# A change to a kernel

A Trainium2 kernel in Tile for eight cores. Each change is traced through the code before it is run; then its result is given, and at the end why.

## The inputs

From the reference program:

~~~python
D_MODEL = 2048
BATCH = 1
SEQ = 256
DEPTH = 1
CTX_LEN = 256
GRID_W = 64
RW_HEAD = 64
RW_WIDTH = D_MODEL // 2
RW_HEADS = RW_WIDTH // RW_HEAD
DECAY_LORA = 64
AAA_LORA = 64
CONV_W = 3
GN_EPS = 64e-5
MLA_HEADS = 8
QK_NOPE = 128
QK_ROPE = 64
QK_DIM = QK_NOPE + QK_ROPE
V_HEAD = 128
MLA_WIDTH = MLA_HEADS * V_HEAD
Q_LORA = 512
KV_LORA = 256
ROPE_BASE = 10000.0
Q_BLOCK = 128
EPS = 1e-6
IN_WIDTHS = (3 * RW_WIDTH,
             RW_WIDTH,
             2 * DECAY_LORA,
             2 * AAA_LORA,
             Q_LORA,
             KV_LORA,
             QK_ROPE,
             MLA_WIDTH,
             2 * D_MODEL)
IN_WIDTH = sum(IN_WIDTHS)
kernel_name = "hybrid_rwkv7_mla_prefix_dit_block"
f32 = jnp.float32
_drawn_inputs = setup_float32
def setup_float32(seed: int = 0) -> dict:
    key = jax.random.key(0)
    ks = iter(jax.random.split(key, 32))
    nrm = lambda shape, s: jax.random.normal(next(ks), shape, f32) * s
    D = D_MODEL
    conv_centre = jnp.array([0.0, 1.0, 0.0], f32)[None, :, None]
    return {
        "x": nrm((BATCH, SEQ, D), 1.0),
        "c": nrm((BATCH, D), 1.0),
        "ctx": nrm((BATCH, CTX_LEN, D), 1.0),
        "c_ctx": nrm((D,), 1.0),
        "norm_w": 1.0 + nrm((DEPTH, D), 0.05),
        "w_mod": nrm((DEPTH, D, 3 * D), 0.5 * D ** -0.5),
        "b_mod": nrm((DEPTH, 3 * D), 0.01),
        "w_in": nrm((DEPTH, D, IN_WIDTH), D ** -0.5),
        "conv_rkv": conv_centre + nrm((DEPTH, CONV_W, 3 * RW_WIDTH), 0.2),
        "w0": jax.random.uniform(next(ks), (DEPTH, 2, RW_WIDTH), f32, -4.0, 1.0),
        "w_decay_up": nrm((DEPTH, 2, DECAY_LORA, RW_WIDTH), 0.1 * DECAY_LORA ** -0.5),
        "a0": nrm((DEPTH, 2, RW_WIDTH), 0.5),
        "w_a_up": nrm((DEPTH, 2, AAA_LORA, RW_WIDTH), 0.5 * AAA_LORA ** -0.5),
        "k_k": 0.85 + nrm((DEPTH, RW_WIDTH), 0.05),
        "k_a": 1.0 + nrm((DEPTH, RW_WIDTH), 0.05),
        "r_k": nrm((DEPTH, RW_HEADS, RW_HEAD), 0.1),
        "ln_x_w": 1.0 + nrm((DEPTH, RW_WIDTH), 0.05),
        "ln_x_b": nrm((DEPTH, RW_WIDTH), 0.01),
        "q_norm_w": 1.0 + nrm((DEPTH, Q_LORA), 0.05),
        "w_uq": nrm((DEPTH, Q_LORA, MLA_HEADS * QK_DIM), Q_LORA ** -0.5),
        "kv_norm_w": 1.0 + nrm((DEPTH, KV_LORA), 0.05),
        "w_ukv": nrm((DEPTH, KV_LORA, MLA_HEADS * (QK_NOPE + V_HEAD)), KV_LORA ** -0.5),
        "q_gain": 1.0 + nrm((DEPTH, QK_DIM), 0.05),
        "k_gain": 1.0 + nrm((DEPTH, QK_DIM), 0.05),
        "w_branch_rwkv": nrm((DEPTH, RW_WIDTH, D), RW_WIDTH ** -0.5),
        "w_branch_mla": nrm((DEPTH, MLA_WIDTH, D), MLA_WIDTH ** -0.5),
        "w_out": nrm((DEPTH, D, D), D ** -0.5),
    }
def setup_float32(seed=0):
    import zlib
    import numpy as np
    out = dict(_drawn_inputs(seed))
    spreads = {}
    factors = {'c_ctx': 2.721,
     'norm_w': 3.056,
     'b_mod': 6.903,
     'w_decay_up': 64.0,
     'k_k': 200.0,
     'k_a': 5.99,
     'ln_x_w': 189.801,
     'ln_x_b': 200.0,
     'q_norm_w': 33.243,
     'w_uq': 6.361,
     'kv_norm_w': 34.882,
     'q_gain': 34.015,
     'k_gain': 34.458}
    for name, (base, spread) in spreads.items():
        noise = np.random.default_rng([zlib.crc32(name.encode()), seed]).standard_normal(out[name].shape)
        drawn = base * np.exp(spread * noise) if base else spread * noise
        out[name] = __import__('jax').numpy.asarray(drawn.astype(out[name].dtype))
    for name, factor in factors.items():
        out[name] = (out[name] * factor).astype(out[name].dtype)
    return out
def setup_inputs():
    return {k: jnp.asarray(v).astype(jnp.bfloat16) for k, v in setup_float32(0).items()}
~~~

## The kernel

This version passes the check below. Parts that the changes do not touch are left out, as marked.

~~~python
import numpy as np
import ml_dtypes
import concourse.bass as bass
import concourse.tile as tile
from concourse import mybir
ALL = ("core_a", "core_b", "hbm")
DUMP = None
def input_shard_spec():
    return {
        "w0": (None, None, ALL),
        "w_decay_up": (None, None, None, ALL),
        "a0": (None, None, ALL),
# ... lines 13 to 37 left out
    bf = np.concatenate([c.astype(np.float32) for c in cols], 1).astype(ml_dtypes.bfloat16)
# ... lines 39 to 55 left out
def kernel(tc, ins, outs):
    nc = tc.nc
    bf = mybir.dt.bfloat16
# ... lines 59 to 61 left out
    OP = mybir.AluOpType
    V, A, G, T = nc.vector, nc.scalar, nc.gpsimd, nc.tensor
# ... lines 64 to 91 left out
    def after(inst, other, sync=True):
        tc.add_manual_dep(
            inst.ins, other.ins.name,
            mybir.DependencyInfo(
                mybir.DependencyClass.Sync if sync else mybir.DependencyClass.NoSync, mybir.DependencyReason.DATA
            ),
            reason="order",
        )
    cpool = tc.tile_pool(name="const", bufs=1)
    wpool = tc.tile_pool(name="wts", bufs=1)
    mpool = tc.tile_pool(name="main", bufs=1)
    pspool = tc.tile_pool(name="ps", bufs=1, space=bass.MemoryType.PSUM)
    ET = mybir.EngineType
    manual = tc.manual_schedule(engines={ET.PE, ET.DVE, ET.Activation})
    with cpool as cp, wpool as wp, mpool as mp, pspool as pp, manual:
        def ps(shape, dt=f32, tag="rw"):
            return pp.tile(shape, dt, tag=tag, bufs={"rw": 2, "rd": 2, "pj": 2, "ml": 2}[tag], name=tag)
# ... lines 109 to 112 left out
        A.dma_start(out=rowsA[0:16, :], in_=ins["c"][0].rearrange("(r f) -> r f", f=128))
        A.dma_start(out=rowsA[16:32, :], in_=ins["c_ctx"][:].rearrange("(r f) -> r f", f=128))
        cb = cp.tile([128, cb_np.shape[1]], bf, name="cb")
        cbt = nc.inline_tensor(cb_np, name="cbt")
        A.dma_start(out=cb[:], in_=cbt[:, :])
        cf = cp.tile([128, 128], f32, name="cf")
        A.dma_start(out=cf[:], in_=nc.inline_tensor(cf_np, name="cft")[:, :])
        identf = cf[:]
        ident, LE, LT, GE, GT, HB = [cb[:, i * 128:(i + 1) * 128] for i in range(6)]
        Ipk, I64, B2 = cb[:, 768:800], cb[:, 800:864], cb[:, 864:866]
        ONES = cb[:, 866:867]
        HC, B264 = cb[:, 868:996], cb[:, 996:998]
        early = tc.tile_pool(name="early", bufs=1)
# ... lines 126 to 145 left out
        G.dma_start(out=rowsN[9:25, :], in_=ins["norm_w"][0].rearrange("(r f) -> r f", f=128))
# ... lines 147 to 149 left out
        ones = cp.tile([128, 128], bf, name="ones")
# ... lines 151 to 154 left out
        G.dma_start(out=rows8[2:6, :], in_=ins["q_norm_w"][0].rearrange("(r f) -> r f", f=128))
        G.dma_start(out=rows8[6:8, :], in_=ins["kv_norm_w"][0].rearrange("(r f) -> r f", f=128))
        G.dma_start(out=oneh[:], in_=cbt[0:8, bass.ds(pid, 1)])
        w0row = mp.tile([128, 2, 128], bf, name="w0row")
        wdu = wp.tile([128, 2, 128], bf, name="wdu")
        wau = wp.tile([128, 2, 128], bf, name="wau")
        epsg = cp.tile([128, 1], f32, name="epsg")
# ... lines 162 to 164 left out
        G.memset(wau[:], 0.0)
        DTb = cp.tile([128, 2, 8, 128], bf, name="DTb")
        D = cp.tile([128, 2, 8, 32], bf, name="D")
# ... lines 168 to 170 left out
        SP.dma_start(out=rowsB[2:3, :], in_=ins["r_k"][0].rearrange("h n -> (h n)").unsqueeze(0))
# ... lines 172 to 175 left out
        def wload(name, n, off, step, gate=None, tag=None, parts=2, free=0):
            t = wp.tile([128, 16, n], bf, name=name, tag=tag or name)
            m = 16 // parts
            for hf in range(parts):
# ... lines 180 to 184 left out
                if gate is not None and hf >= free:
                    after(i, gate)
            return t
        pr = ps([128, 32], bf, "ml")
# ... lines 189 to 192 left out
        A.activation(thc[:], colA[:], AF.Tanh, scale=0.5)
# ... lines 194 to 202 left out
        for b in (0, 2, 3):
            A.activation(xsq[:], xs[:, b, :], AF.Square, accum_out=ss[:, b:b + 1])
        V.tensor_tensor_reduce(xsq2[:], xs[:, 1, :], xs[:, 1, :], 1.0, 0.0, OP.mult, OP.add, accum_out=ss[:, 1:2])
        nlast = {}
        def newton(st):
            v = ss[:, 2 * st:2 * st + 2]
            V.tensor_scalar(v, v, 1.0 / 2048, 1e-6, OP.mult, OP.add)
            nlast[st] = rsqrt(mp, rs[:, 2 * st:2 * st + 2], v, 2, f"rx{st}", eng=G if st else V)
        def rsbc(st):
            prb = ps([128, 256], f32, "ml")
            for b2 in range(2):
                T.matmul(
                    prb[:, b2 * 128:b2 * 128 + 128], rs[:, 2 * st + b2:2 * st + b2 + 1].to_broadcast([128, 128]),
# ... lines 216 to 221 left out
        def xtrans(b, gs=(0, 1)):
            for g in gs:
                pt = ps([128, 8, 128], bf, ("rw", "rd", "pj", "rw")[b])
# ... lines 225 to 228 left out
        def xevac(b, g, rsb):
            dst = xT[:, 8 * g:8 * g + 8, b * 128:b * 128 + 128]
            b2 = b % 2
            rb = rsb[:, b2 * 128:b2 * 128 + 128].unsqueeze(1).to_broadcast([128, 8, 128])
            if b2 and g:
                xr = ep.tile([128, 8, 128], bf, tag="xr", bufs=2, name="xr")
                A.copy(xr[:], pts[b, g][:])
                nlast['xe'] = G.tensor_tensor(dst, xr[:], rb, OP.mult)
                after(nlast['xe'], nlast[1], sync=False)
            else:
                V.tensor_tensor(dst, pts[b, g][:], rb, OP.mult)
        pmod = ps([128, 4, 2], f32, "ml")
# ... lines 241 to 251 left out
        def warm(n):
            pwarm = ps([128, 512], f32, "ml")
            for _ in range(n):
# ... lines 255 to 268 left out
        prn = ps([128, 29], bf, "rd")
# ... lines 270 to 277 left out
        lastm = V.tensor_tensor(
            modv[:].rearrange("p (j c) -> p j c", c=2), pmod[:],
            colN[:, 25:29].unsqueeze(2).to_broadcast([128, 4, 2]), OP.add,
# ... lines 281 to 283 left out
        pr2 = ps([128, 7], bf, "ml")
        T.transpose(pr2[:], rowsB[:], cb[0:7, 0:7])
        psc = ps([128, 1], f32, "ml")
# ... lines 287 to 293 left out
        for j in range(9):
            A.activation(dconv[:, j, :], ident, AF.Copy, scale=colN[:, j:j + 1])
        w_lo = wload("w_lo", 128, 4096, 128, lastm, parts=4, free=2)
        w_k = wload("w_k", 128, 1024, 128, lastm)
        for d in range(2):
            after(SP.dma_start(out=wdu[64 * d:64 * d + 64, d, :], in_=ins["w_decay_up"][0, d]), lastm)
            after(SP.dma_start(out=wau[64 * d:64 * d + 64, d, :], in_=ins["w_a_up"][0, d]), lastm)
        hT = mp.tile([128, 16, 512], bf, name="hT", tag="hT")
        warm(10)
        xevac(2, 1, rsb1)
        kk_c, ka_c, rk_c, lnw_c, lnb_c = [colB[:, i:i + 1] for i in range(5)]
        mav = modA[:].rearrange("p r (j c) -> p r j c", c=2)
        g1 = mp.tile([128, 2, 16], f32, name="g1")
        sh = mp.tile([128, 2, 16], f32, name="sh")
        for c in range(2):
            V.scalar_tensor_tensor(
                g1[:, c, :].rearrange("p (r b) -> p r b", b=2), mav[:, :, 2:4, c], 1.0,
                colN[:, 9:25].rearrange("p (r b) -> p r b", b=2), OP.add, OP.mult,
            )
            V.tensor_copy(sh[:, c, :].rearrange("p (r b) -> p r b", b=2), mav[:, :, 0:2, c])
        def modulate(c, kts=range(16)):
            for kt in kts:
                h = hT[:, kt, 256 * c:256 * c + 256]
                hi = xT[:, kt, 256 * c:256 * c + 256]
                e = ("VAGVAGVAGVAGVAGV", "GVAGVAVGAVGAVGAV")[c][kt]
                if e == "A":
                    A.activation(h, hi, AF.Identity, bias=sh[:, c, kt:kt + 1], scale=g1[:, c, kt:kt + 1])
                else:
                    nlast["md" if e == "G" else "mv"] = (G if e == "G" else V).tensor_scalar(
                        h, hi, g1[:, c, kt:kt + 1], sh[:, c, kt:kt + 1], OP.mult, OP.add
                    )
        def proj(dst, w, c, kts=range(16)):
            cs = slice(256 * c, 256 * c + 256)
            for kt in kts:
                T.matmul(dst[:, cs], w[:, kt, :], hT[:, kt, cs], start=kt == 0, stop=kt == 15)
        lo = mp.tile([128, 512], bf, name="lo")
        loA = mp.tile([128, 8, 512], bf, name="loA", tag="loA")
        pl = ps([128, 512], f32, "rw")
# ... lines 332 to 366 stand in the diff
            T.matmul(plss[:, b:b + 1], losq[:, b * 128:b * 128 + 128], ONES, start=True, stop=True)
        lss = mp.tile([128, 4], f32, name="lss")
        lssA = mp.tile([128, 8, 4], f32, name="lssA")
        lastls = V.tensor_copy(lss[:], plss[:])
        broadcast(lssA[:], lss[:], "lss")
        w_v = wload("w_v", 128, 2048, 128, lastlo)
        cm = cp.tile([128, 5, 2, 32], mybir.dt.uint8, name="cm")
        after(SP.dma_start(
            out=cm[:].rearrange("p a b c -> p (a b c)"), in_=nc.inline_tensor(cm_np, name="cmt")[:, :]
        ), lastls)
        wuq = wp.tile([128, 4, 192], bf, name="wuq")
        wukv = wp.tile([128, 2, 256], bf, name="wukv")
        after(SP.dma_start(out=wuq[:], in_=ins["w_uq"][0].rearrange("(kt p) n -> p kt n", p=128)), lastls)
        after(SP.dma_start(out=wukv[:], in_=ins["w_ukv"][0].rearrange("(kt p) n -> p kt n", p=128)), lastls)
        w_r = wload("w_r", 128, 0, 128, lastls)
        w_kr = wload("w_kr", 64, 5120, 0, lastls)
        gains = mp.tile([128, 2, 192], bf, name="gains")
        after(SP.dma_start(out=gains[:, 0, :], in_=ins["q_gain"][0].partition_broadcast(128)), lastls)
        after(SP.dma_start(out=gains[:, 1, :], in_=ins["k_gain"][0].partition_broadcast(128)), lastls)
        rope = cp.tile([128, 2, 2, 64], f32, name="rope")
        after(SP.dma_start(
            out=rope[:].rearrange("p a b c -> p (a b c)"), in_=nc.inline_tensor(rope_np, name="ropet")[:, :]
        ), lastls)
        w_zr = wload("w_zr", 128, 3072, 128, lastls)
        gb = mp.tile([128, 256], bf, name="gb")
        after(SP.dma_start(out=gb[:], in_=bm[bass.ds(pid * 256 + 4096, 256)].partition_broadcast(128)), lastls)
        w_zm = wload("w_zm", 128, 5184, 128, lastls, tag="w_v")
        w_gm = wload("w_gm", 256, 8256, 256, lastls)
        w_gr = wload("w_gr", 256, 6208, 256, lastls)
        wbm = wp.tile([128, 8, 256], bf, name="wbm", tag="w_lo")
        after(SP.dma_start(out=wbm[:], in_=ins["w_branch_mla"][0].rearrange("(kt p) n -> p kt n", p=128)), lastls)
        wbr = wp.tile([128, 8, 256], bf, name="wbr", tag="w_k")
        after(SP.dma_start(out=wbr[:], in_=ins["w_branch_rwkv"][0].rearrange("(kt p) n -> p kt n", p=128)), lastls)
        wo = wp.tile([128, 16, 256], bf, name="wo")
        after(SP.dma_start(out=wo[:], in_=ins["w_out"][0].rearrange("(kt p) n -> p kt n", p=128)), lastls)
        wg = wp.tile([128, 16, 256], bf, name="wg")
        after(SP.dma_start(out=wg[:], in_=w_mod[:, :, bass.ds(pid * 256 + 4096, 256)]), lastls)
        xres = mp.tile([128, 2, 256], bf, name="xres")
        after(SP.dma_start(
            out=xres[:], in_=ins["x"][0].rearrange("(b p) n -> p b n", p=128)[:, :, bass.ds(pid * 256, 256)]
        ), lastls)
        a0h = mp.tile([128, 2], f32, name="a0h")
        G.tensor_scalar(a0h[:], colB[:, 5:7], 0.5, None, OP.mult)
# ... lines 410 to 417 left out
        kT = lp.tile([128, 512], bf, name="kT", tag="kT")
        kx = lp.tile([128, 512], bf, name="kx", tag="kx")
        ksq = lp.tile([128, 512], bf, name="ksq", tag="ksq")
        kkn = lp.tile([128, 512], bf, name="kkn")
        twd = lp.tile([128, 512], bf, name="twd", tag="twd")
        lw = lp.tile([128, 4, 2, 128], bf, name="lw", tag="lw")
        kss = mp.tile([128, 8], f32, name="kss")
        krs = mp.tile([128, 8], f32, name="krs")
        krb = mp.tile([128, 8, 64], bf, name="krb")
        cst = -0.5 * float(np.exp(-0.5))
        puv = ps([128, 512], f32, "pj")
        pws = []
        def warm2(n):
            pwarm = ps([128, 512], f32, "pj")
            for _ in range(n):
                T.matmul(pwarm[:], ident, hT[:, 0, :], start=True, stop=True)
        def mk_pw(hb):
            pw = ps([128, 2, 256], f32, "ml" if hb else "rw")
            for b2 in range(2):
                b = 2 * hb + b2
                T.matmul(
                    pw[:, b2, :], twd[:, b * 128:b * 128 + 128], wdu[:].rearrange("p a c -> p (a c)"),
                    start=True, stop=False,
                )
                T.matmul(pw[:, b2, :], ones[:], w0row[:].rearrange("p a c -> p (a c)"), start=False, stop=True)
            thw = lp.tile([128, 512], f32, tag="thw", bufs=2, name="thw")
            A.activation(thw[:], pw[:].rearrange("p a c -> p (a c)"), AF.Tanh, scale=0.5)
            pws.append(thw)
        def mk_lw(hb):
            V.tensor_scalar(
# ... lines 448 to 478 stand in the diff
        bh = lp.tile([128, 2, 512], bf, name="bh")
        Kh = lp.tile([128, 2, 512], bf, name="Kh")
        rho = lp.tile([128, 2, 256], bf, name="rho")
        kms = lp.tile([128, 2, 256], bf, name="kms")
        PC = lp.tile([128, 4, 4, 2], bf, name="PC")
        vT = lp.tile([128, 512], bf, name="vT")
        rT = lp.tile([128, 256], bf, name="rT")
        keep = []
        allm = ((LT, LE, GT), (GT, GE, LT))
        def cum(d, i):
            pc = ps([128, 512], f32, ("rw", "rd", "ml")[i])
            for b in range(4):
                T.matmul(pc[:, b * 128:b * 128 + 128], lw[:, b, d, :], allm[d][i], start=True, stop=True)
            keep[d][0].append(pc)
        for d in range(2):
            E1 = lp.tile([128, 512], bf, tag="E1", bufs=2, name="E1")
            E2 = lp.tile([128, 256], bf, tag="E2", bufs=2, name="E2")
            E3 = lp.tile([128, 512], bf, tag="E3", bufs=2, name="E3")
            E4 = lp.tile([128, 512], bf, tag="E4", bufs=2, name="E4")
            bn = lp.tile([128, 512], bf, tag="bn", bufs=2, name="bn")
            km = lp.tile([128, 512], bf, tag="km", bufs=2, name="km")
            na = lp.tile([128, 512], bf, tag="na", bufs=2, name="na")
            fm = lp.tile([128, 512], bf, tag="fm", bufs=2, name="fm")
            V.tensor_scalar(na[:], thas[d][:], -0.5, -0.5, OP.mult, OP.add)
            keep.append(([], E2, E4, bn, km, fm, E3, E1, na))
        proj(puv, w_v, 0, range(0, 6))
        cum(0, 0)
        cum(0, 1)
        pkb = ps([128, 512], f32, "ml")
        for b in range(4):
            T.matmul(
                pkb[:, b * 128:b * 128 + 128], krb[:, 2 * b:2 * b + 2, :].rearrange("p a c -> p (a c)"), ident,
                start=True, stop=True,
            )
        V.tensor_tensor(kkn[:], kx[:], pkb[:], OP.mult)
# ... lines 514 to 523 stand in the diff
            A.activation(E3[:], pcs[1][:], AF.Exp, scale=-1.0)
            V.tensor_tensor(bn[:], na[:], kkn[:], OP.mult)
# ... lines 526 to 539 stand in the diff
            G.tensor_tensor(km[:], fm[:], kT[:], OP.mult)
            G.tensor_tensor(KK[:, d, :], km[:], E3[:], OP.mult)
        Rt = lp.tile([128, 2, 8, 128], bf, name="Rt", tag="Rt")
        bht = lp.tile([128, 8, 128], bf, name="bht", tag="thw", bufs=2)
        Kht = lp.tile([128, 8, 128], bf, name="Kht", tag="kap2")
        Vt = lp.tile([128, 4, 128], bf, name="Vt")
        NT = lp.tile([128, 2, 8, 128], bf, name="NT", tag="NT")
        AkT = lp.tile([128, 2, 8, 128], bf, name="AkT", tag="AkT")
        Bb = lp.tile([128, 2, 4, 128], bf, name="Bb", tag="lw")
        Bk = lp.tile([128, 2, 4, 128], bf, name="Bk", tag="thw", bufs=2)
        X = lp.tile([128, 2, 8, 32], bf, name="X")
        DT = lp.tile([128, 2, 8, 32], bf, name="DT")
        TR = lp.tile([128, 2, 8, 128], bf, name="TR")
        def tposes(src, tag="rw"):
            pt = ps([128, 8, 128], bf, tag)
            for b in range(4):
                for d in range(2):
                    T.transpose(pt[:, 2 * b + d, :], src[:, d, b * 128:b * 128 + 128], ident)
            return pt
        def amat(dst, lhs, rhs, h, half, mask, tag, pool=False):
            pm = ps([128, 2, 2, 128], f32, tag)
            for b2 in range(2):
                b = 2 * half + b2
                for d in range(2):
                    T.matmul(
                        pm[:, b2, d, :], lhs[64 * h:64 * h + 64, d, b * 128:b * 128 + 128],
                        rhs[64 * h:64 * h + 64, d, b * 128:b * 128 + 128], start=True, stop=True,
                    )
            dv = dst[:, h, 4 * half:4 * half + 4, :].rearrange("p (b d) c -> p b d c", d=2)
            mk = mask[:].unsqueeze(1).to_broadcast([128, 2, 2, 128])
            if pool:
                A.copy(dv, pm[:])
                pmask.append(G.tensor_tensor(dv, dv, mk, OP.mult))
            else:
                V.tensor_tensor(dv, pm[:], mk, OP.mult)
            return None
        def mlev(l):
            return cm[:, l].unsqueeze(1).to_broadcast([128, 4, 2, 32])
        def dview(h):
            return D[:, h].rearrange("p (b d) c -> p b d c", d=2)
        pxs = {}
        def st_px1(h, l):
            px = ps([128, 8, 32], f32, "rd")
            for s in range(8):
                T.matmul(px[:, s, :], NT[:, h, s, :], Ipk if l == 0 else D[:, h, s, :], start=True, stop=True)
            pxs[h] = px
        def st_dt(h):
            V.transpose(DT[:, h].rearrange("p s c -> p (s c)"), D[:, h].rearrange("p s c -> p (s c)"))
            for q in range(4):
                V.tensor_copy(
                    DTb[32 * q:32 * q + 32, h, :, 32 * q:32 * q + 32], DT[32 * q:32 * q + 32, h]
                )
        def st_pred(h, l):
            V.copy_predicated(dview(h), mlev(l), pxs[h][:].rearrange("p (b d) c -> p b d c", d=2))
        def st_px2(h):
            px = ps([128, 8, 32], f32, "rd")
            for s in range(8):
                T.matmul(px[:, s, :], DTb[:, h, s, :], X[:, h, s, :], start=True, stop=True)
            pxs[h] = px
        fills = []
        pur = ps([128, 512], f32, "pj")
        def f_r(part):
            return lambda: proj(pur, w_r, 0, range(4 * part, 4 * part + 4))
        def fill(n=1):
            for _ in range(n):
                if fills:
                    fills.pop(0)()
        def f_rt():
            ptk = tposes(kap)
            A.copy(Rt[:, :, :, 0:64], ptk[:].rearrange("p s (h c) -> p h s c", h=2))
        def f_vt():
            ptv = ps([128, 4, 128], bf, "rw")
            for b in range(4):
                T.transpose(ptv[:, b, :], vT[:, b * 128:b * 128 + 128], ident)
            A.copy(Vt[:], ptv[:])
        def f_ak(h, half):
            return lambda: amat(AkT, KK, kap, h, half, strict, "rw", True)
        def f_pak(h):
            def run():
                pak = ps([128, 8, 64], f32, "rw")
                for s in range(8):
                    T.matmul(
                        pak[:, s, :], AkT[:, h, s, :], Vt[:, s // 2, 64 * h:64 * h + 64], start=True, stop=True
                    )
                A.copy(Rt[:, h, :, 64:128], pak[:])
            return run
# ... lines 626 to 633 left out
        def f_q(b):
            def run():
                if b == 0:
                    st["q"] = ps([128, 2, 192], f32, "ml")
                for i in range(4):
                    T.matmul(
                        st["q"][:, b, :], loA[:, 2 + i, b * 128:b * 128 + 128], wuq[:, i, :],
                        start=i == 0, stop=i == 3,
                    )
                if b == 1:
                    A.copy(qraw[:], st["q"][:])
            return run
        def f_kv(b):
            def run():
                if b % 2 == 0:
                    st["kv"] = ps([128, 2, 256], f32, "ml")
                for i in range(2):
                    T.matmul(
                        st["kv"][:, b % 2, :], loA[:, 6 + i, b * 128:b * 128 + 128],
                        wukv[:, i, :], start=i == 0, stop=i == 1,
                    )
                if b % 2:
                    A.copy(kvraw[:, b - 1:b + 1, :], st["kv"][:])
            return run
        def f_kr(b):
            def run():
                if b == 0:
                    st["kr"] = ps([128, 4, 64], f32, "ml")
                for kt in range(16):
                    T.matmul(
                        st["kr"][:, b, :], hT[:, kt, b * 128:b * 128 + 128], w_kr[:, kt, :],
                        start=kt == 0, stop=kt == 15,
                    )
                if b == 3:
                    A.copy(krr[:], st["kr"][:])
            return run
        pmask = []
        def f_seq(*fs):
            def run():
                for f in fs:
                    f()
            return run
        def evac_u(pu, ub, S):
            A.copy(ub[:, :, 2:258], pu.rearrange("p (s t) -> p s t", s=S))
        def f_vconv():
            st["pv"] = conv(2, ub_v, 2, "pj")
        def f_vT():
            A.copy(vT[:], st["pv"])
        def f_rc():
            evac_u(pur[:, 0:256], ub_r, 1)
        def f_rconv():
# ... lines 685 to 709 stand in the diff
        def f_bh(d):
            def run():
                V.tensor_tensor(bh[:, d, :], keep[d][3][:], keep[d][2][:], OP.mult)
            return run
        def f_bht():
            ptb = tposes(bh, "rw")
            A.copy(bht[:], ptb[:])
# ... lines 717 to 729 stand in the diff
            st_px1(0, l)
            st_dt(0)
            st_x(0)
# ... lines 733 to 765 stand in the diff
        G.tensor_scalar(rkt[:], rT[:], rk_c, None, OP.mult)
        G.tensor_tensor(prod[:], rkt[:], kms[:, 0, :], OP.mult)
        st_dt(0)
        fill()
        st_dt(1)
        fill()
        for h in range(2):
            for half in range(2):
                ptr = ps([128, 4, 128], f32, "rw")
                for s4 in range(4):
                    s = 4 * half + s4
# ... lines 777 to 786 stand in the diff
        for q in range(4):
            r = slice(32 * q, 32 * q + 32)
            for h in range(2):
                hh = slice(64 * h, 64 * h + 64)
                for s in range(8):
                    T.matmul(
                        pms[q][hh, s, :], TR[r, h, s, 0:64], bht[r, s, hh], start=True, stop=True,
                        tile_position=(32 * q, 64 * h),
                    )
            V.tensor_tensor(Mt[:, q], pms[q][:], Pd[q][:], OP.add)
        pbs = [ps([128, 8, 64], f32, ("rd", "rw")[q // 2]) for q in range(4)]
        for q in range(4):
            r = slice(32 * q, 32 * q + 32)
            for h in range(2):
                hh = slice(64 * h, 64 * h + 64)
                for s in range(8):
                    T.matmul(
                        pbs[q][hh, s, :], Kht[r, s, hh], Vt[r, s // 2, hh], start=True, stop=False,
                        tile_position=(32 * q, 64 * h),
                    )
                    T.matmul(
                        pbs[q][hh, s, :], bht[r, s, hh], TR[r, h, s, 64:128], start=False, stop=True,
                        tile_position=(32 * q, 64 * h),
                    )
            A.copy(Bh[:, q], pbs[q][:])
        QT = lp.tile([128, 4, 128], bf, name="QT", tag="twd")
        def f_b(dst, lhs, h):
            return lambda: amat(dst, lhs, rho, h, 0, incl, "pj")
        def f_qt():
            pq = ps([128, 4, 128], f32, "pj")
            for s in range(4):
                for h in range(2):
                    hh = slice(64 * h, 64 * h + 64)
# ... lines 820 to 824 left out
        py = []
        def f_intra(h):
            def run():
                py.append(ps([128, 256], f32, "rw"))
                hh = slice(64 * h, 64 * h + 64)
# ... lines 830 to 837 left out
        def f_z(w, name, part):
            def run():
                if part == 0:
                    zs[name] = ps([128, 512], f32, "pj")
                proj(zs[name], w, 0, range(4 * part, 4 * part + 4))
                if part == 3:
                    pz = zs[name][:, 0:256]
                    th = lp.tile([128, 256], bf, name=name + "_th")
                    A.activation(th[:], pz, AF.Tanh, scale=0.5)
# ... lines 847 to 851 left out
        Hc = lp.tile([128, 256], f32, name="Hc", tag="fm", bufs=2)
        Gc = lp.tile([128, 256], f32, name="Gc", tag="fm", bufs=2)
# ... lines 854 to 866 left out
        tmp = lp.tile([128, 2, 2, 64], f32, name="ropetmp", tag="E4", bufs=2)
        tm2 = lp.tile([128, 2, 2, 64], f32, name="ropetm2", tag="E4", bufs=2)
# ... lines 869 to 873 left out
        def f_sq():
            for b in range(2):
                A.activation(scr[:], qraw[:, b, :], AF.Square, accum_out=sq[:, b:b + 1])
            for b in range(4):
                A.activation(scr[:, 0:128], kvraw[:, b, 0:128], AF.Square, accum_out=sq[:, 2 + b:3 + b])
                A.activation(scr[:, 0:64], krr[:, b, :], AF.Square, accum_out=sq[:, 6 + b:7 + b])
# ... lines 880 to 891 left out
        def f_qn():
# ... lines 893 to 896 left out
            for b in range(4):
                A.activation(vt2[:, b, :], kvraw[:, b, 128:256], AF.Copy, scale=rq[:, 2 + b:3 + b])
# ... lines 899 to 918 left out
        def f_split(i):
            x4, src, n = ((qx, qn, 2), (kx4, kn, 4))[i]
            def run():
                if n == 4:
                    G.memset(kx4[:, :, 3, 64:128], 0.0)
                A.copy(x4[:, :, 0, :], src[:, :, 0:128])
                G.tensor_tensor(x4[:, :, 1, :], src[:, :, 0:128], x4[:, :, 0, :], OP.subtract)
                A.copy(x4[:, :, 2, 0:64], src[:, :, 128:192])
# ... lines 927 to 931 left out
        def f_tq():
            ptq = ps([128, 6, 128], bf, "ml")
# ... lines 934 to 936 left out
        def f_tk(hb):
            def run():
                ptk4 = ps([128, 2, 4, 128], bf, "ml")
# ... lines 940 to 942 left out
                (A.copy if hb else V.tensor_copy)(
# ... lines 944 to 946 left out
        scale = 192.0 ** -0.5
        att = {}
        def f_sc(b, part):
            prs = ((0, 0), (0, 1), (1, 0), (2, 2), (2, 3))
            def run():
                if part == 0:
                    att[b] = ps([128, 512], f32, "ml")
# ... lines 954 to 959 left out
                if part == 2:
                    mx = mp.tile([128, 1], f32, tag="mx", bufs=2, name="mx")
                    V.reduce_max(mx[:], att[b][:], axis=mybir.AxisListType.X)
                    V.tensor_scalar(mx[:], mx[:], -scale, None, OP.mult)
                    att["mx", b] = mx
            return run
        def f_sm(b):
            def run():
                P = lp.tile([128, 512], bf, tag="E3", bufs=2, name="P")
                sm = mp.tile([128, 1], f32, tag="sm", bufs=2, name="sm")
                A.activation(P[:], att[b][:], AF.Exp, bias=att["mx", b][:], scale=scale, accum_out=sm[:])
# ... lines 971 to 974 left out
        def f_pt(b):
            def run():
                ptp = ps([128, 4, 128], bf, "ml")
# ... lines 978 to 983 left out
        def f_om():
            pom = ps([128, 256], f32, "ml")
# ... lines 986 to 991 left out
        def f_g(j, part):
            w = w_gr if j < 2 else w_gm
            def run():
# ... lines 995 to 1001 left out
                if part == 3:
                    A.activation(gates[:, j, :], pgs[j][:], AF.Tanh, scale=0.5)
# ... lines 1004 to 1006 left out
        def f_gx():
            pgm = ps([128, 256], f32, "pj")
            for kt in range(16):
                T.matmul(
                    pgm[:], sc[:, kt, 0:1].to_broadcast([128, 128]), wg[:, kt, :], start=kt == 0, stop=kt == 15
# ... lines 1012 to 1018 left out
        def f_bp(dst, lhs, h):
            return lambda: amat(dst, lhs, rho, h, 0, incl, "pj", True)
        def f_sqa(*idx):
            def run():
                for i in idx:
                    if i < 2:
                        A.activation(scr[:], qraw[:, i, :], AF.Square, accum_out=sq[:, i:i + 1])
                    elif i < 6:
                        A.activation(scr[:, 0:128], kvraw[:, i - 2, 0:128], AF.Square, accum_out=sq[:, i:i + 1])
                    else:
                        A.activation(scr[:, 0:64], krr[:, i - 6, :], AF.Square, accum_out=sq[:, i:i + 1])
            return run
        def f_zz(w, name, part):
            def run():
                if part == 0:
                    zs[name] = ps([128, 512], f32, "pj")
                proj(zs[name], w, 0, range(2 * part, 2 * part + 2))
                if part == 7:
                    pz = zs[name][:, 0:256]
                    th = lp.tile([128, 256], bf, name=name + "_th")
                    A.activation(th[:], pz, AF.Tanh, scale=0.5)
# ... lines 1040 to 1044 left out
        def f_gg(j, part):
            w = w_gr if j < 2 else w_gm
            def run():
# ... lines 1048 to 1054 left out
                if part == 7:
                    A.activation(gates[:, j, :], pgs[j][:], AF.Tanh, scale=0.5)
                    V.tensor_scalar(gates[:, j, :], gates[:, j, :], 0.5, 0.5, OP.mult, OP.add)
            return run
        fill(99)
        fills += [f_seq(f_b(Bb, bet, 0), f_lsum), f_seq(f_kr(0), f_sqa(0)), f_seq(f_b(Bb, bet, 1), f_sqa(1)), f_kr(1),
                  f_seq(f_bp(Bk, KK, 0), f_sqa(2)), f_kr(2), f_seq(f_bp(Bk, KK, 1), f_sqa(3)), f_kr(3), f_qt, f_sqa(4, 5),
                  f_intra(0), f_seq(f_intra(1), f_sqa(6, 7)), f_sqa(8, 9), f_rq]
        fills += [f_zz(w_zr, "zr", i) for i in range(8)] + [f_rk, f_hc, f_qn]
        fills += [f_zz(w_zm, "zm", i) for i in range(2)] + [f_kn, f_rope(0), f_rope(1)]
        fills += [f_zz(w_zm, "zm", i) for i in range(2, 8)] + [f_split(0), f_split(1)]
        fills += [f_gg(2, i) for i in range(8)] + [f_tq, f_tk(0), f_tk(1)]
        fills += [f_sc(0, 0), f_sc(0, 1), f_sc(0, 2), f_sm(0), f_sc(1, 0), f_sc(1, 1), f_sc(1, 2), f_sm(1)]
        fills += [f_gg(3, i) for i in range(8)] + [f_pt(0), f_pt(1), f_om]
        fills += [f_gg(j, i) for j in (0, 1) for i in range(8)]
# ... lines 1070 to 1086 left out
        for k in range(1, 15):
            for h in range(2):
                hh = slice(64 * h, 64 * h + 64)
                pz = ps([128, 2, 64], f32, "rd")
                for d in range(2):
                    b, q = orders[d][k]
                    T.matmul(pz[hh, d, :], I64[hh, :], Bh[hh, q, 2 * b + d, :], start=d == 0, stop=False)
# ... lines 1094 to 1096 left out
                (V.tensor_copy if h == 0 else A.copy)(Z[hh, k + 1], pz[hh])
                if k >= 8:
                    inter(k, h)
                fill()
        inter(15, 0)
        inter(15, 1)
        fill(99)
        yb = lp.tile([128, 256], bf, name="yb")
        V.tensor_copy(yb[0:64, :], py[0][0:64, :])
        A.copy(yb[64:128, :], py[1][64:128, :])
        dump(yb[:], "y")
        pyc = ps([128, 256], f32, "rw")
        T.matmul(pyc[:], HC, yb[:], start=True, stop=True)
        ysq = lp.tile([128, 256], bf, name="ysq")
        A.activation(ysq[:], pyc[:], AF.Square)
        yc = lp.tile([128, 256], f32, name="yc", tag="E1", bufs=2)
        V.tensor_tensor(yc[:], pyc[:], Gc[:], OP.mult)
        pvr = ps([128, 4], f32, "rd")
# ... lines 1115 to 1117 left out
        A.activation(sd[:], pvr[:], AF.Sqrt, bias=epsg[:])
        V.reciprocal(sd[:], sd[:])
        rnb = mp.tile([128, 4, 64], bf, name="rnb")
        V.tensor_copy(rnb[:], sd[:].unsqueeze(2).to_broadcast([128, 4, 64]))
        pnb = ps([128, 256], f32, "rd")
# ... lines 1123 to 1133 left out
        fill(99)
        mm = lp.tile([128, 2, 256], f32, name="mm", tag="bet")
# ... lines 1136 to 1141 left out
        for b in range(2):
            ts = slice(128 * b, 128 * b + 128)
            mg = lp.tile([128, 2, 128], bf, name="mg", tag="kT" if b else "ksq")
            for j in range(2):
# ... lines 1146 to 1148 left out
                t = lp.tile([128, 128], f32, tag="bn", bufs=2, name="mr")
# ... lines 1150 to 1153 left out
            mgs.append(mgA)
        f_gx()
        for b in range(2):
            ts = slice(128 * b, 128 * b + 128)
            mgA = mgs[b]
            pf = ps([128, 256], f32, "rw")
# ... lines 1160 to 1164 left out
            t = lp.tile([128, 256], f32, tag="fm", bufs=2, name="mf")
# ... lines 1166 to 1168 left out
            finA = mp.tile([128, 8, 256], bf, name=f"finA{b}", tag="loA" if b else "orA")
# ... lines 1170 to 1174 left out
~~~

## The check

Each version is built for the chip and then run in the instruction-level simulator with its race detector on. The run must end, and the outputs must be finite and agree with the reference within bounds. A version can fail by a data race, a semaphore race, a deadlock, NaN or inf, wrong values, a read of memory that it has not written, or a refusal by the build. The simulator fills memory that was never written with NaN and refuses most reads of bytes that still belong to an earlier tile. Tile gives a tile its slot at its first write; tiles of one tag take their slots in the order in which the code first writes them, while other ready work may be reordered; a deadlock over slots is found when the kernel is built.

## Change 1, to the kernel above

~~~diff
--- before.py
+++ after.py
@@ -332,35 +332,35 @@
         puk = ps([128, 512], f32, "rd")
         modulate(0)
         xevac(3, 0, rsb1)
-        modulate(1, range(8))
         proj(pl, w_lo, 0)
         V.tensor_scalar(lo[:, 0:256], pl[:, 0:256], scol[:], None, OP.mult)
         broadcast(loA[:, :, 0:256], lo[:, 0:256], "lorx")
-        modulate(1, range(8, 16))
+        modulate(1)
         proj(puk, w_k, 0)
         proj(pl, w_lo, 1)
-        after(G.memset(DTb[:], 0.0), nlast['md'], sync=False)
-        for d in range(2):
-            after(G.tensor_copy(D[:, d], Ipk.unsqueeze(1).to_broadcast([128, 8, 32])), nlast['md'], sync=False)
-        strict = cp.tile([128, 2, 128], bf, name="strict")
-        incl = cp.tile([128, 2, 128], bf, name="incl")
-        after(G.tensor_copy(strict[:, 0, :], LT), nlast['md'], sync=False)
-        after(G.tensor_copy(strict[:, 1, :], GT), nlast['md'], sync=False)
-        after(G.tensor_copy(incl[:, 0, :], LE), nlast['md'], sync=False)
-        after(G.tensor_copy(incl[:, 1, :], GE), nlast['md'], sync=False)
         early.__exit__(None, None, None)
         late = tc.tile_pool(name="late", bufs=1, reuse_waits="tile")
         lp = late.__enter__()
         lastlo = V.tensor_scalar(lo[:, 256:512], pl[:, 256:512], scol[:], None, OP.mult)
         broadcast(loA[:, :, 256:512], lo[:, 256:512], "lorc")
-        losq = lp.tile([128, 512], bf, name="losq")
-        A.activation(losq[:], pl[:], AF.Square)
         ub_k = mp.tile([128, 2, 260], bf, name="k_u")
         ub_v = mp.tile([128, 2, 260], bf, name="v_u")
         ub_r = mp.tile([128, 1, 260], bf, name="r_u")
         for ub in (ub_k, ub_v, ub_r):
             G.memset(ub[:, :, 0:2], 0.0)
             G.memset(ub[:, :, 258:260], 0.0)
+        after(G.memset(DTb[:], 0.0), lastlo)
+        for d in range(2):
+            after(G.tensor_copy(D[:, d], Ipk.unsqueeze(1).to_broadcast([128, 8, 32])), lastlo)
+        strict = cp.tile([128, 2, 128], bf, name="strict")
+        incl = cp.tile([128, 2, 128], bf, name="incl")
+        after(G.tensor_copy(strict[:, 0, :], LT), lastlo)
+        after(G.tensor_copy(strict[:, 1, :], GT), lastlo)
+        after(G.tensor_copy(incl[:, 0, :], LE), lastlo)
+        after(G.tensor_copy(incl[:, 1, :], GE), lastlo)
+        losq = lp.tile([128, 512], bf, name="losq")
+        A.copy(ub_k[:, 0, 2:258], puk[:, 0:256])
+        A.activation(losq[:], pl[:], AF.Square)
         proj(puk, w_k, 1)
         plss = ps([128, 4], f32, "ml")
         for b in range(4):
@@ -448,31 +448,32 @@
                 lw[:, 2 * hb:2 * hb + 2].rearrange("p a b c -> p (a b c)"), pws[hb][:], cst, cst, OP.mult, OP.add
             )
         A.activation(twd[:, 0:256], loA[:, 0, 0:256], AF.Tanh)
-        A.copy(ub_k[:, 0, 2:258], puk[:, 0:256])
+        A.copy(ub_k[:, 1, 2:258], puk[:, 256:512])
         mk_pw(0)
-        A.copy(ub_k[:, 1, 2:258], puk[:, 256:512])
-        warm2(5)
+        thas = [lp.tile([128, 512], bf, tag="tha", bufs=2, name="tha") for _ in range(2)]
+        def mk_tha(c):
+            cs = slice(256 * c, 256 * c + 256)
+            pa = ps([128, 2, 256], f32, "rd")
+            for d in range(2):
+                T.matmul(pa[:, d, :], wau[:, d, :], loA[:, 1, cs], start=True, stop=True)
+            for d in range(2):
+                A.activation(thas[d][:, cs], pa[:, d, :], AF.Tanh, scale=0.5, bias=a0h[:, d:d + 1])
         pkf = conv(1, ub_k, 2, "rw")
+        mk_tha(0)
         A.activation(ksq[:], pkf, AF.Square, scale=kk_c)
         mk_lw(0)
         V.tensor_scalar(kx[:], pkf, kk_c, None, OP.mult)
         A.activation(twd[:, 256:512], loA[:, 0, 256:512], AF.Tanh)
-        warm2(4)
+        warm2(2)
         pss = ps([128, 8], f32, "ml")
         for b in range(4):
             T.matmul(pss[:, 2 * b:2 * b + 2], ksq[:, b * 128:b * 128 + 128], B2, start=True, stop=True)
         mk_pw(1)
         V.tensor_scalar(kss[:], pss[:], 1e-12, None, OP.add)
         rsqrt(mp, krs[:], kss[:], 8, "rk")
+        mk_tha(1)
         mk_lw(1)
         V.tensor_copy(krb[:], krs[:].unsqueeze(2).to_broadcast([128, 8, 64]))
-        thas = []
-        for d in range(2):
-            pa = ps([128, 512], f32, "rd")
-            T.matmul(pa[:], wau[:, d, :], loA[:, 1, :], start=True, stop=True)
-            tha = lp.tile([128, 512], bf, tag="tha", bufs=2, name="tha")
-            A.activation(tha[:], pa[:], AF.Tanh, scale=0.5, bias=a0h[:, d:d + 1])
-            thas.append(tha)
         kap = lp.tile([128, 2, 512], bf, name="kap", tag="kap")
         bet = lp.tile([128, 2, 512], bf, name="bet", tag="bet")
         KK = lp.tile([128, 2, 512], bf, name="KK", tag="KK")
@@ -514,10 +515,9 @@
         V.tensor_copy(kT[:], pkf)
         cum(1, 0)
         cum(1, 1)
-        proj(puv, w_v, 0, range(6, 14))
         cum(0, 2)
         cum(1, 2)
-        proj(puv, w_v, 0, range(14, 16))
+        proj(puv, w_v, 0, range(6, 16))
         for d in range(2):
             pcs, E2, E4, bn, km, fm, E3, E1, na = keep[d]
             A.activation(E1[:], pcs[0][:], AF.Exp)
@@ -526,14 +526,14 @@
             V.tensor_tensor(kap[:, d, :], kkn[:], E1[:], OP.mult)
             V.tensor_tensor(bet[:, d, :], bn[:], E3[:], OP.mult)
         for d in range(2):
+            A.activation(keep[d][2][:], keep[d][0][2][:], AF.Exp)
+        for d in range(2):
             pcs, E2 = keep[d][:2]
             A.activation(
                 PC[:, :, :, d].rearrange("p q b -> p b q"),
                 pcs[1][:].rearrange("p (b q t) -> p b q t", b=4, t=32)[:, :, :, 31 if d == 0 else 0], AF.Exp,
             )
             A.activation(E2[:], pcs[1][:, 0:256], AF.Exp)
-        for d in range(2):
-            A.activation(keep[d][2][:], keep[d][0][2][:], AF.Exp)
         for d in range(2):
             pcs, E2, E4, bn, km, fm, E3 = keep[d][:7]
             G.tensor_scalar(fm[:], thas[d][:], kah[:, 0:1], kah[:, 1:2], OP.mult, OP.add)
@@ -685,25 +685,21 @@
             st["pr"] = conv(0, ub_r, 1, "pj")
         def f_rT():
             A.copy(rT[:], st["pr"])
+        Pd = [
+            lp.tile([128, 8, 64], bf, tag="tha" if q < 2 else "na", bufs=2, name="Pd") for q in range(4)
+        ]
+        def mk_pd(E, q):
+            return E.tensor_tensor(
+                Pd[q][:], I64.unsqueeze(1).to_broadcast([128, 8, 64]),
+                PC[:, q].rearrange("p b d -> p (b d)").unsqueeze(2).to_broadcast([128, 8, 64]), OP.mult,
+            )
+        mk_pd(G, 3)
+        lastpd = mk_pd(G, 2)
         st_tp = {}
         def f_tp(name, src, tag):
             def run():
                 st_tp[name] = tposes(src, tag)
             return run
-        for h in range(2):
-            amat(NT, bet, kap, h, 0, strict, "ml" if h else "rw")
-            amat(NT, bet, kap, h, 1, strict, "ml" if h else "rw")
-            if h == 0:
-                proj(puv, w_v, 1, range(0, 8))
-            if h == 1:
-                proj(puv, w_v, 1, range(8, 16))
-                evac_u(puv[:], ub_v, 2)
-                st_px1(0, 0)
-        st_pred(0, 0)
-        st_px1(1, 0)
-        f_vconv()
-        f_vT()
-        st_pred(1, 0)
         def f_rt():
             ptk = tposes(kap)
             A.copy(Rt[:, :, :, 0:64], ptk[:].rearrange("p s (h c) -> p h s c", h=2))
@@ -717,13 +713,26 @@
         def f_kht():
             ptK = tposes(Kh, "rw")
             V.tensor_copy(Kht[:], ptK[:])
+        mk_pd(V, 0)
+        for h in range(2):
+            amat(NT, bet, kap, h, 0, strict, "ml" if h else "rw")
+            amat(NT, bet, kap, h, 1, strict, "ml" if h else "rw")
         f_rt()
+        proj(puv, w_v, 1, range(0, 8))
+        st_px1(0, 0)
+        proj(puv, w_v, 1, range(8, 14))
+        st_pred(0, 0)
+        st_px1(1, 0)
+        proj(puv, w_v, 1, range(14, 16))
+        evac_u(puv[:], ub_v, 2)
+        st_pred(1, 0)
         fills += [
-            f_r(0), f_vt, f_r(1), f_seq(f_r(2), f_bh(0)),
-            f_r(3), f_ak(0, 0), f_seq(f_rc, f_ak(0, 1), f_bh(1)), f_q(0),
-            f_ak(1, 0), f_ak(1, 1), f_rconv, f_seq(f_rT, f_q(1), f_bht),
-            f_kv(0), f_pak(0), f_kv(1), f_pak(1), f_kv(2), f_kv(3),
+            f_seq(f_ak(0, 0), f_ak(0, 1)), f_seq(f_vconv, f_bh(0)),
+            f_seq(f_vT, f_ak(1, 0), f_ak(1, 1)), f_seq(f_r(0), f_bh(1)),
+            f_seq(f_r(1), f_vt), f_seq(f_r(2), f_pak(0)),
+            f_seq(f_r(3), f_bht), f_seq(f_rc, f_pak(1), f_q(0)),
         ]
+        fills += [f_rconv, f_seq(f_rT, f_q(1)), f_kv(0), f_kv(1), f_kv(2), f_kv(3)]
         def st_x(h):
             A.copy(X[:, h], pxs[h][:])
         for l in range(1, 5):
@@ -733,33 +742,21 @@
             fill()
             if l > 1:
                 st_pred(1, l - 1)
+            st_px2(0)
             st_px1(1, l)
             st_dt(1)
             st_x(1)
             fill()
-            st_px2(0)
             st_pred(0, l)
-            fill()
             st_px2(1)
-            if l == 4:
-                st_pred(1, 4)
-            fill()
+        st_pred(1, 4)
         for d in range(2):
             km, E4 = keep[d][4], keep[d][2]
             after(G.tensor_tensor(Kh[:, d, :], km[:], E4[:], OP.mult), pmask[3], sync=False)
         for d in range(2):
             G.tensor_tensor(rho[:, d, :], rT[:], keep[d][1][:], OP.mult)
-        Pd = [
-            lp.tile([128, 8, 64], bf, tag="tha" if q < 2 else "na", bufs=2, name="Pd") for q in range(4)
-        ]
-        def mk_pd(E, q):
-            return E.tensor_tensor(
-                Pd[q][:], I64.unsqueeze(1).to_broadcast([128, 8, 64]),
-                PC[:, q].rearrange("p b d -> p (b d)").unsqueeze(2).to_broadcast([128, 8, 64]), OP.mult,
-            )
         rkt = lp.tile([128, 256], bf, name="rkt")
         prod = lp.tile([128, 256], bf, name="prod")
-        lastpd = mk_pd(G, 3)
         for d in range(2):
             after(G.tensor_copy(kms[:, d, :], keep[d][4][:, 0:256]), lastpd, sync=False)
         G.tensor_tensor(kms[:, 0, :], kms[:, 0, :], kms[:, 1, :], OP.add)
@@ -777,10 +774,8 @@
                     T.matmul(ptr[:, s4, :], DTb[:, h, s, :], Rt[:, h, s, :], start=True, stop=True)
                 (V.tensor_copy if half == 0 else A.copy)(TR[:, h, 4 * half:4 * half + 4, :], ptr[:])
             if h == 0:
-                mk_pd(V, 0)
                 f_kht()
                 mk_pd(V, 1)
-        mk_pd(V, 2)
         Mt = lp.tile([128, 4, 8, 64], bf, name="Mt", tag="NT")
         Bh = lp.tile([128, 4, 8, 64], bf, name="Bh", tag="AkT")
         pms = [ps([128, 8, 64], f32, ("rd", "rw")[q // 2]) for q in range(4)]
~~~

### Trace

1. The diff in order.
 - Hunk 332: `modulate(1)` becomes one call; the G fills of `DTb`, `D`, `strict`, `incl` move after `lastlo`; `A.copy(ub_k[:, 0, ...])` moves ahead of `proj(puk, w_k, 1)`.
 - Hunk 448: `thas` is filled in column halves by `mk_tha` (tag "rd", two calls); warm-up matmuls shrink.
 - Hunk 514: `proj(puv, w_v, 0, 6..16)` comes after all the `cum` calls.
 - Hunk 526: the E4 exponentials go ahead of PC and E2.
 - Hunk 685: `Pd` (tags "tha" and "na") and `mk_pd` move up; the NT block moves down.
 - Hunk 717: `f_rt`, the second half of `puv` and level 0 are interleaved; `fills` is regrouped into 8 + 6 entries.
 - Hunk 733: the level loop is reordered and two `fill()` calls per trip go.
 - Hunk 777: late `mk_pd` calls go.

2. Hunk 332. Does the early copy of `puk[:, 0:256]` clash with the next projection in the same 2 KiB bank? `proj(puk, w_k, 0)` writes columns 0:256 and stops at kt=15, then ACT copies, then `proj(puk, w_k, 1)` starts. Tile orders a same-bank pair of two engines. The `start` at kt=0 of the second group clears written-bits over the bank but not data, as the Trainium skill's PSUM page states, and the first group is finished. `ub_k` is now created above the copy. `D` is written on G before `st_pred` writes over part of it, and `strict` before `amat`. `lastlo` is a DVE instruction that depends on none of these G writes, so no cycle forms.

3. Hunk 448. `pa` is [128,2,256] fp32, 2 KiB, one bank. The "rd" order is puk, pa(c=0), pa(c=1), cum(0,1), cum(1,1). With two slots, pa(c=1) takes puk's slot; its last reader `A.copy(ub_k[:, 1, 2:258], puk[:, 256:512])` stands earlier on ACT. The reads cover `loA[:, 1, 0:256]` and then `256:512`, both sent by earlier broadcasts. Each `thas[d]` gets columns 0:256 and 256:512 before `na` reads all 512. First writes go thas[0], thas[1]. Closed.

4. Hunks 514 and 526. In tag "ml" the order is pss, pw(1), pkb, cum(0,2), cum(1,2). cum(0,2) takes pw(1)'s slot after its Tanh, or pss's if that is the free one; pkb's reader, the `kkn` multiply, is already issued on DVE before the next cum. `puv` lives in "pj", another bank, so delaying kt 6..15 leaves its accumulation intact. E4, E2 and PC read finished cumulative sums, so swapping them alters no operand.

5. Hunk 685. Do `Pd[3]` and `Pd[2]` overwrite live `na`? The `na` tiles are last read by `V.tensor_tensor(bn[:], na[:], kkn[:], OP.mult)`, above. Pd[0] and Pd[1] follow `thas`, whose last printed readers are the G `fm` operations, also above. `mk_pd(V, 0)` waits for those and they need no later DVE work. All tiles are 512 bf16 per partition, and PC is written by ACT above. The operands are SBUF, legal on G. Closed.

6. Hunk 733, "rd" slots, called A and B. Level 0 uses px(0,0)=A and px(1,0)=B, both consumed by `st_pred` before the loop. Trip l=1: px1(0)=A; px2(0)=B, freed by `st_pred(1, 0)`; px1(1)=A, freed by `st_x(0)`; px2(1) takes A, freed by `st_x(1)`, or B, freed by `st_pred(0, 1)`, both of which precede it. Trip l=2: px2(0) can take px1(0)'s slot, freed by `st_x(0)`, and for the other slot `if l > 1: st_pred(1, l - 1)` stands just ahead. Trip l=4 is alike, and `st_pred(1, 4)` follows the loop. `pxs[1]` still names px2(1) when each `st_pred(1, ...)` reads it. No slot cycle.

7. The fill count. Each trip now holds one `fill()` after `st_x(0)` and one after `st_x(1)`: 4 × 2 = 8 pops. The printed list has eight entries up to `f_seq(f_rc, f_pak(1), f_q(0))`:
 - trip 1: `f_ak(0, *)`; `f_vconv`+`f_bh(0)`
 - trip 2: `f_vT`+`f_ak(1, *)`; `f_r(0)`+`f_bh(1)`
 - trip 3: `f_r(1)`+`f_vt`; `f_r(2)`+`f_pak(0)`
 - trip 4: `f_r(3)`+`f_bht`; `f_rc`+`f_pak(1)`+`f_q(0)`
 
 `pmask` therefore has four entries, so `pmask[3]` exists. `f_vt` follows `f_vT`, and `f_pak` follows `f_vt` and the masks. `f_rconv` is entry 9 and `f_seq(f_rT, f_q(1))` entry 10; neither has run.

8. Who writes `rT` before its first read? The only printed writer is `A.copy(rT[:], st["pr"])` in `f_rT`, entry 10. After the loop the code issues `st_pred(1, 4)`, the two Kh products, then `G.tensor_tensor(rho[:, d, :], rT[:], keep[d][1][:], OP.mult)`. Next come `kms` and `G.tensor_scalar(rkt[:], rT[:], rk_c, None, OP.mult)`. Only after these stand `st_dt(0)`, `fill()` (pops `f_rconv`), `st_dt(1)`, `fill()` (pops `f_rT`). So three G reads of `rT` are traced before any write.

9. Does something else fill `rT` in time? Before the change each trip had four `fill()` calls, 16 pops, and `f_rT` was entry 12 of 18, popped in trip 3; the reads then came after it. Now the pops end two entries short. Tile's tracking follows traced order: the later copy becomes a write after a read, so G is not made to wait for it, and the scheduler cannot move it ahead. Lines 626 to 633 are left out; extra entries placed there would only push `f_rT` later.

10. What the read meets: `rT` has its own name and default tag in `late` and no earlier write. Its slot has no contents belonging to it, either NaN fill or an older tile's bytes. The reads are in straight-line code, so this holds on every schedule. An outright refusal at build, because the tile has no slot at the read, is a weaker possibility.

11. Remaining: "pj" runs puv, pv, pur, pr, each evacuated before reuse (`evac_u(puv[:], ub_v, 2)`, `f_vT`, `f_rc`). `Pd[1]` is still made by `mk_pd(V, 1)` before the Mt adds. Nothing else outranks step 8.

12. Forecast: the one certain fault is `rho` (and `rkt`) reading `rT` before `f_rT` has written it. The expected first report is a read of unwritten memory, ahead of any NaN it would spread.

Verdict before the run: it reads memory that it has not written, or goes out of bounds (chance of passing: 3 in 100).

### Result

The version read memory that it had not written, or went out of bounds.

~~~text
concourse.bass_interp.WorkerFailure: Worker process crashed during simulation: 1 (exit code 1), 2 (exit code 1), 3 (exit code 1), 4 (exit code 1), 5 (exit code 1), 6 (exit code 1), 7 (exit code 1), 8 (exit code 1)
Worker 1 raised RuntimeError: Attempt to read data for sbuf tensor rT_717 (id: 103) accessed memory that's potentially conflicting with
- xs_126 (line 128, id: 10)
(The other workers' errors are in this exception's `raised`, and on stderr.)
~~~

## Trying a fix

Steps 8 to 10 found this. `rT_717` is read by the `rho` products before `f_rT` writes it; its bytes still belong to `xs_126`. Eight pops stop two entries short. The repair pops `f_rconv` and `f_seq(f_rT, f_q(1))` after the loop, keeping the reordered levels.

~~~diff
--- before.py
+++ after.py
@@ -751,4 +751,5 @@
             st_px2(1)
         st_pred(1, 4)
+        fill(2)
         for d in range(2):
             km, E4 = keep[d][4], keep[d][2]
~~~

The eight loop pops end with `f_rc`, so the two new ones run `f_rconv` and then `f_rT`, before `rho` and `rkt`. `f_q(1)` closes the "ml" tile that `f_q(0)` opened; the four `f_kv` entries remain for later fills, whose pairs stay in order. The risk is a slot or order fault hidden behind the crash, in the moved `Pd` tiles or in left-out tiles that share tags. The printed slot orders close, so a pass is likely. Chance of passing: 84 in 100.

The patched version passed the check.

The run confirms that `rT` is now written before its reads and shows no second fault; the patched version was not run on a chip. The patch cures the fault. It gives up the spacing of `f_rconv` and `f_seq(f_rT, f_q(1))` around the late `st_dt` calls, where `f_kv(0)` and `f_kv(1)` now stand. Another place: move `rho`, `rkt` and `prod` below those calls. The message names no instruction, so `rho` as the reader is inferred.

## Why change 1 failed

The rule is in the code: `fill()` runs one entry of `fills` per call, and Tile takes dependencies in traced order, so a consumer traced before its writer is never made to wait for it. Before the change the longer loop protected these reads. A chip would be harmed too: `rho` and `rkt` would be computed from stale bytes, since no wait can put a later-traced write first.

The trace in hindsight. Steps 7 and 8 decided it, and a recount agrees, as it does for step 9's 16 pops with `f_rT` twelfth of 18.

One slip: step 6, "`pxs[1]` still names px2(1) when each `st_pred(1, ...)` reads it", fails for `st_pred(1, 0)`, which reads the tile of `st_px1(1, 0)`; it holds for levels 1 to 4, and no slot conclusion changes.

The result settles step 10's choice: the bytes belonged to an older tile, and the build did not refuse. Extra entries in the left-out lines, step 9's caution, did not matter: two more pops were enough. The pass of the patched version bears out step 11's view that nothing else outranks step 8.

To carry over. When a change removes calls that pop a work queue or regroups its entries, recount the pops up to each read of a tile that an entry writes, whether the read stands in straight-line code or in another entry, and check that the writing entry has already run.
